# A change to a kernel

A Trainium2 kernel in raw Bass. Each change is traced through the code before it is run; then its result is given, and at the end why.

## The inputs

From the reference program:

~~~python
D_MODEL = 1024
BATCH = 1
SEQ = 512
DEPTH = 2
DEC_BATCH = 8
DEC_SEQ = 16
PAST_LEN = 256
CHUNK = 64
Q_BLOCK = 128
EPS = 1e-6
FOX_HEADS = 6
FOX_DIM = 64
FOX_W = FOX_HEADS * FOX_DIM
DSA_HEADS = 4
DSA_DIM = 64
DSA_W = DSA_HEADS * DSA_DIM
IDX_HEADS = 8
IDX_DIM = 32
TOPK_MAX = 256
MLA_HEADS = 6
MLA_Q_LORA = 256
MLA_KV_LORA = 128
MLA_NOPE = 64
MLA_ROPE = 32
MLA_V = 64
MLA_W = MLA_HEADS * MLA_V
ROPE_THETA = 10000.0
REL_BUCKETS = 32
REL_MAX_DIST = 128
D_FF = -(-8 * D_MODEL // (3 * 256)) * 256
IN_SPLITS = (FOX_W, FOX_W, FOX_W, FOX_HEADS,
             DSA_W, DSA_DIM, DSA_DIM, IDX_HEADS * IDX_DIM, IDX_DIM, IDX_HEADS,
             MLA_Q_LORA, MLA_KV_LORA, MLA_ROPE)
D_IN = sum(IN_SPLITS)
kernel_name = 'hybrid_streaming_encoder_step'
~~~

The reference program's inputs, by name, type and shape:

~~~text
x_prompt: float32 [1, 512, 1024]
x_sample: float32 [8, 16, 1024]
cache_fox_k: float32 [2, 8, 256, 6, 64]
cache_fox_v: float32 [2, 8, 256, 6, 64]
cache_fox_logf: float32 [2, 8, 256, 6]
cache_dsa_k: float32 [2, 8, 256, 64]
cache_dsa_v: float32 [2, 8, 256, 64]
cache_idx_k: float32 [2, 8, 256, 32]
cache_mla_ckv: float32 [2, 8, 256, 128]
cache_mla_kpe: float32 [2, 8, 256, 32]
rel_bias: float32 [32, 4]
norm_mix: float32 [2, 1024]
w_in: float32 [2, 1024, 2254]
fox_gq: float32 [2, 64]
fox_gk: float32 [2, 64]
fox_bf: float32 [2, 6]
dsa_gq: float32 [2, 64]
dsa_gk: float32 [2, 64]
idx_gk: float32 [2, 32]
mla_gqa: float32 [2, 256]
mla_wqb: float32 [2, 256, 576]
mla_gqn: float32 [2, 64]
mla_gqr: float32 [2, 32]
mla_gkv: float32 [2, 128]
mla_gkr: float32 [2, 32]
mla_wkvb: float32 [2, 128, 768]
mla_gkn: float32 [2, 64]
w_fox_out: float32 [2, 384, 1024]
w_dsa_out: float32 [2, 256, 1024]
w_mla_out: float32 [2, 384, 1024]
w_gate: float32 [2, 1024, 3072]
w_o: float32 [2, 1024, 1024]
norm_ffn: float32 [2, 1024]
w_ffn_in: float32 [2, 1024, 5632]
w_ffn_out: float32 [2, 2816, 1024]
~~~

## The kernel

This version passes the check below. Parts that the changes do not touch are left out, as marked.

~~~python
from contextlib import ExitStack
import concourse.bass as bass
from concourse import mybir
F32 = mybir.dt.float32
F32R = mybir.dt.float32r
BF16 = mybir.dt.bfloat16
ALU = mybir.AluOpType
ACT = mybir.ActivationFunctionType
AX = mybir.AxisListType
P = 128
D, DEPTH, SEQ, DECB, DECT, PAST = 1024, 2, 512, 8, 16, 256
FH, DH, MH, IH = 6, 4, 6, 8
HD, IDM, ROPE = 64, 32, 32
QL, KVL = 256, 128
DFF = 2816
TT = (SEQ + DECB * DECT) // P
PT_TILES = SEQ // P
NTOK = TT * P
HALF = NTOK // 2
KD = D // P
MD = HD + ROPE
EPS = 1e-6
K_PROMPT = min(256, SEQ // 4)
K_SAMPLE = min(256, (PAST + DECT) // 4)
PAD = -K_SAMPLE % 8
NEG, FILL, PICKED, PICK_AT, HUGE = -1e30, -3.0e38, -3.3e38, -3.2e38, 3.0e38
IDX_SCALE = float(IDM) ** -0.5 * float(IH) ** -0.5
GROUPS = [(1158, 384), (1542, 296), (0, 384), (384, 384), (768, 390), (1838, 416)]
FF_GROUPS = [8, 8, 6]
C_IN = 0
C_GATE = C_IN + 4 * len(GROUPS)
C_O = C_GATE + 4 * KD
C_FF = C_O + 8
CHUNKS = C_FF + sum(3 * k for k in FF_GROUPS)
CONST = {}
# ... lines 36 to 40 left out
NCONST = _at
MASK = {}
# ... lines 43 to 46 left out
NMASK = _at
GAIN = {}
# ... lines 49 to 53 left out
NGAIN = _at
FOX_ITEMS = [("fox", h, t) for h in range(FH) for t in range(PT_TILES)] + [("foxs", None, b) for b in range(DECB)]
MLA_ITEMS = [("mla", h, t) for h in range(MH) for t in range(PT_TILES)] + [("mlas", None, b) for b in range(DECB)]
DSA_ITEMS = [("dsa", h, t) for t in range(PT_TILES) for h in range(DH)] + [("dsas", None, b) for b in range(DECB)]
I_FOX, I_MLA, I_DSA = 0, len(FOX_ITEMS), len(FOX_ITEMS) + len(MLA_ITEMS)
ALL_ITEMS = FOX_ITEMS + MLA_ITEMS + DSA_ITEMS
N_ITEMS = len(ALL_ITEMS)
I_FOXS, I_MLAS, I_DSAS = I_MLA - DECB, I_DSA - DECB, N_ITEMS - DECB
IX_JOBS = [(t, h) for t in range(PT_TILES - 1, 0, -1) for h in range(IH)]
PICKS = [("s", r, r == (K_SAMPLE + PAD) // 8 - 1) for r in range((K_SAMPLE + PAD) // 8)] \
    + [(t, r, r == K_PROMPT // 8 - 1) for t in range(PT_TILES - 1, 0, -1) for r in range(K_PROMPT // 8)]
SIDE = [[] for _ in range(N_ITEMS + 4)]
# ... lines 66 to 85 left out
_ORDER = ("index_sum", "mlas_values", "mla_turn", "mlas_turn", "mla_norm", "mlas_norm", "mla_expand", "mlas_keys", "mla_latent",
# ... lines 87 to 89 left out
_JOBS_OF = {"mlas_values": 2, "mla_turn": 4, "mlas_turn": 2, "mla_expand": 4, "mlas_keys": 2, "mla_latent": 1,
            "mlas_latent": 1, "foxs": 3, "dsas_turn": 1, "index": 1}
JOB, JOBS = {}, 0
DSA_ORDER = [TT - 1] + list(range(PT_TILES))
# ... lines 94 to 99 left out
ROOT, ROOT_WIDTHS = {}, []
# ... lines 101 to 106 left out
RSLOT = 4
class Signal:
    def __init__(self, sem, per_layer=0, credit=0):
        self.sem, self.per_layer, self.credit = sem, per_layer, credit
    def at(self, layer, n):
        return layer * self.per_layer + (self.credit + n)
def build_program(nc, io):
    ctx = ExitStack()
    with ctx:
        def sig(name, per_layer=0, credit=0):
            return Signal(ctx.enter_context(nc.semaphore(name)), per_layer, credit)
        top = [704]
        def take(nbytes):
            at = top[0]
            top[0] += (nbytes + 31) // 32 * 32
            return at
        def place(name, shape, off, dt=F32):
            return nc.alloc_sbuf_tensor_at(name, shape, dt, offset=off)
# ... lines 125 to 180 left out
        x_sb = place("x_sb", [P, TT, D], r_x)
# ... lines 182 to 282 left out
        eps = place("eps", [P, 1], r_sm + 224)
        def cst(name, a=0, b=None, rows=P):
            at, w = CONST[name]
            return consts[0:rows, at + a:at + (w if b is None else b)]
        def msk(name, a=0, b=None, rows=P):
            at, w = MASK[name]
            return masks[0:rows, at + a:at + (w if b is None else b)]
        def gn(name):
            at, w = GAIN[name]
            return gains[:, at:at + w]
        ps = ctx.enter_context(nc.psum_tensor("ps", [P, 8, 512], F32))
        ident = cst("ident")
        STORED = 16 * TT
        chunk_landed = [sig(f"chunk_landed{k}", 16 * CHUNKS // 2) for k in range(2)]
        hi_made, lo_made, w_used = sig("hi_made", CHUNKS), sig("lo_made", CHUNKS, 2), sig("w_used", CHUNKS, 2)
# ... lines 298 to 306 left out
        tile_done, proj_out = sig("tile_done", row_groups * (TT - 1)), sig("proj_out", len(GROUPS) * TT)
        x_added = sig("x_added", (2 + 2 * len(FF_GROUPS)) * TT, TT)
# ... lines 309 to 330 left out
        def rows_bcast(ap, n):
            return bass.AP(tensor=ap.tensor, offset=ap.offset, ap=[list(ap.ap[0]), [0, n]] + [list(x) for x in ap.ap[1:]])
        def cols_bcast(ap, n):
            return bass.AP(tensor=ap.tensor, offset=ap.offset, ap=[list(x) for x in ap.ap] + [[0, n]])
        def stepped(ap, step, n):
            return bass.AP(tensor=ap.tensor, offset=ap.offset, ap=[list(ap.ap[0]), [step, n], list(ap.ap[-1])])
        def item_shape(i):
            kind, h, t = ALL_ITEMS[i]
            rows = {"foxs": 96, "mlas": 96, "dsas": DH * DECT}.get(kind, P)
            blocks = t + 1 if rows == P else PAST // P + 1
            return kind, h, t, rows, blocks, blocks * P
        def output_parts(i):
            kind, h, t, rows, _, _ = item_shape(i)
            bank = 4 + i % 2
            if rows == P:
                r = slice(HD * (h % 2), HD * (h % 2) + HD)
                return [(r, h // 2, slice(t * P, (t + 1) * P), ps[r, bank, 0:P])]
            pairs = rows // 32
            cols = slice(SEQ + DECT * t, SEQ + DECT * t + DECT)
            return [(slice(HD * e, HD * e + HD), slice(0, pairs), cols,
                     stepped(ps[HD * e:HD * e + HD, bank, DECT * e:DECT * e + DECT], 2 * DECT, pairs)) for e in range(2)]
        SCALE = {"fox": HD ** -0.5, "mla": MD ** -0.5, "dsa": HD ** -0.5}
# ... lines 353 to 356 left out
        def out_rows(name, layer, t):
            if t < PT_TILES:
                a = io["p_" + name]
                return a[layer, 0, t * P:(t + 1) * P]
            a = io["s_" + name]
            return a.rearrange("l b s h d -> l (b s) h d")[layer] if len(a.shape) == 5 else a.rearrange("l b s d -> l (b s) d")[layer]
        def norm_bank(q, j):
            return 2 + j % 3 if q else 6 + j % 2
        block = ctx.enter_context(nc.Block())
        def own_wait(eng, tick):
            eng.sem_inc(tick.sem, 1)
        @block.sync
        def _(sp):
            sp.dma_start(onehot[:, :], io["onehot"]).then_inc(tab_in.sem, 16)
            sp.dma_start(relb[:, :, :], io["rel_bias"]).then_inc(tab_in.sem, 16)
            for t in range(TT):
                sp.dma_start(x_sb[:, t, :], x_rows[t]).then_inc(x0_in.sem, 16)
            sp.dma_start(gnorm[:, :], io["norms"][0].partition_broadcast(P)).then_inc(gnorm_in.sem, 16)
            sp.dma_start(consts[:, :], io["consts"]).then_inc(const_in.sem, 16)
            for L in range(DEPTH):
                def chunk(c, slot, width=1024, layer=L):
                    sp.wait_ge(lo_made.sem, lo_made.at(layer, c - 1))
                    own_wait(sp, sp_tick)
                    sp.dma_start(raw[slot][:, 0:width], io["weights"][layer, c, :, 0:width]).then_inc(chunk_landed[slot].sem, 16)
                def store_x():
                    for t in range(TT):
                        sp.dma_start(y_rows[t], x_sb[:, t, :]).then_inc(y_out.sem, 16)
                if L == 0:
                    chunk(0, 0, 2 * GROUPS[0][1])
# ... lines 386 to 393 left out
                def past(name, b):
                    return io["cache_" + name][L, b].rearrange("(j p) n -> p j n", p=P)
                def all_past(name):
                    return io["cache_" + name][L].rearrange("b (j p) n -> p b j n", p=P)
# ... lines 398 to 482 left out
                for t in range(TT):
                    sp.dma_start(x_sb[:, t, :], y_rows[t]).then_inc(x_in.sem, 16)
                with sp.Fori(0, (C_O - C_GATE) // 2) as i:
                    for k in range(2):
# ... lines 487 to 497 left out
                if L + 1 < DEPTH:
                    chunk(0, 0, 2 * GROUPS[0][1], L + 1)
                    chunk(1, 1, 2 * GROUPS[0][1], L + 1)
                sp.wait_ge(x_added.sem, x_added.at(L, 8 * TT))
                own_wait(sp, sp_tick)
                store_x()
# ... lines 504 to 508 left out
        def _(pe):
            pe.sem_inc(w_used.sem, w_used.credit)
            pe.wait_ge(tab_in.sem, 32)
            for h in range(DH):
                for half in range(2):
                    mm = pe.matmul(ps[:, 2 * h + half, 0:HALF], relb[:, h, :], onehot[:, half * HALF:(half + 1) * HALF], start=True, stop=True)
            mm.then_inc(tab_done.sem, 1)
            pe.wait_ge(const_in.sem, 16)
            w_of = lambda slot: ((w_hi[slot], 0), (w_hi[slot], 1), (w_lo[slot], 0))
            for L in range(DEPTH):
                def norm_transposes(q, t):
                    pe.wait_ge(ln_xn.sem, ln_xn.at(L, TT * q + t + 1))
                    for half in range(2):
                        j = 2 * t + half
                        if j >= 3 - (q == 0):
                            pe.wait_ge(ln_lo.sem, ln_lo.at(L, 2 * TT * q + j - 1 - q))
                        for k in range(4):
                            last = pe.transpose(ps[:, norm_bank(q, j), k * P:(k + 1) * P],
                                                xn[:, t % 2, (4 * half + k) * P:(4 * half + k + 1) * P], ident)
                        last.then_inc(ln_tr.sem, 1)
                def row_chunk(c, slot, width, x_pair, k0, first, last, bank0, bank_free):
                    pe.wait_ge(lo_made.sem, lo_made.at(L, c + 1))
                    for t in range(TT):
                        if first:
                            bank_free(t)
                        for kk in range(2):
                            for n, (w, x) in enumerate(w_of(slot)):
                                mm = pe.matmul(ps[:, (bank0 + t) % 8, 0:width], x_pair[x][:, k0 + kk, t * P:(t + 1) * P],
                                               w[:, kk * width:(kk + 1) * width],
                                               start=first and kk == 0 and n == 0, stop=last and kk == 1 and n == 2)
                        if last and t < TT - 1:
                            mm.then_inc(tile_done.sem, 1)
                    mm.then_inc(w_used.sem, 1)
                h_pair, mix_pair, act_pair = (h_hi, h_lo), (mix_hi, mix_lo), (act_hi, act_lo)
                def column_tile(pair, slot, w0, nk, x_pair):
                    for kk in range(nk):
                        for n, (w, x) in enumerate(w_of(slot)):
                            for half in range(2):
                                mm = pe.matmul(ps[:, 2 * pair + half, 0:HALF],
                                               w[:, (w0 + kk) * P:(w0 + kk + 1) * P],
                                               x_pair[x][:, kk, half * HALF:(half + 1) * HALF],
                                               start=kk == 0 and n == 0, stop=kk == nk - 1 and n == 2)
                    return mm
                norm_transposes(0, 0)
                norm_transposes(0, 1)
                def proj_bank_free(n):
                    if n < TT:
                        if n + 2 < TT:
                            norm_transposes(0, n + 2)
                        pe.wait_ge(ln_lo.sem, ln_lo.at(L, 2 * n + 2))
                    if n >= 8:
                        pe.wait_ge(proj_out.sem, proj_out.at(L, n - 7))
# ... lines 561 to 564 left out
                def bank_of(j):
                    if j >= 2:
                        pe.wait_ge(tp_out.sem, tp_out.at(L, j - 1))
                    return 6 + j % 2
                def moved(j):
                    pe.wait_ge(tp_out.sem, tp_out.at(L, j))
                    own_wait(pe, pe_tick)
                def transposes(j, blocks):
                    bank = bank_of(j)
                    own_wait(pe, pe_tick)
                    for n, src in enumerate(blocks):
                        rows, cols = src.shape[0], src.shape[-1]
                        last = pe.transpose(ps[0:cols, bank, n * P:n * P + rows], src, cst("ident", 0, rows, rows))
                    last.then_inc(tp_done.sem, 1)
                def block(a, n):
                    return bass.AP(tensor=a.tensor, offset=a.offset + n * P, ap=[list(a.ap[0]), [1, P]])
                def scores(i):
# ... lines 582 to 621 left out
                    else:
# ... lines 623 to 629 left out
                        mm = pe.matmul(out, msk("rsel", HD * t, HD * (t + 1)), pen_streams[:, :], start=False, stop=True)
                    mm.then_inc(it_scores.sem, 1)
                def turn(i):
                    _, _, _, rows, blocks, _ = item_shape(i)
                    pe.wait_ge(it_norm.sem, it_norm.at(L, i + 1))
                    if i:
                        pe.wait_ge(it_pt.sem, it_pt.at(L, i))
                    if rows < 96:
                        own_wait(pe, pe_tick)
                    for j in range(blocks):
                        last = pe.transpose(ps[:, 3, j * P:j * P + rows], probs[0:rows, i % 3, j * P:(j + 1) * P],
                                            cst("ident", 0, rows, rows))
                    last.then_inc(it_tr.sem, 1)
                def values(i):
# ... lines 644 to 664 left out
                    if kind in ("foxs", "mlas"):
                        for pair in range(FH // 2):
                            for j in range(blocks):
# ... lines 668 to 671 left out
                                mm = pe.matmul(ps[:, bank, 32 * pair:32 * pair + 32], v, pt[:, j * P + 32 * pair:j * P + 32 * pair + 32],
                                               start=j == 0, stop=j == blocks - 1)
                    mm.then_inc(it_pv.sem, 1)
                def beside(kind, n):
                    if (kind, n) not in JOB:
# ... lines 677 to 696 left out
                    if kind == "mla_expand":
                        moved(JOB["mla_latent", n] + 1)
                        for half in range(2):
                            bank = bank_of(j + half)
                            for k in range(2):
                                mm = pe.matmul(ps[:, bank, 0:288], ct[:, s, k, :], wqb[:, k, 288 * half:288 * half + 288],
                                               start=k == 0, stop=k == 1)
                            mm.then_inc(tp_done.sem, 1)
                        for half in range(2):
                            bank = bank_of(j + 2 + half)
# ... lines 707 to 739 left out
                pe.wait_ge(masks_made.sem, 1)
                pe.wait_ge(proj_out.sem, proj_out.at(L, TT * (len(GROUPS) - 1)))
                pe.wait_ge(dsa_ready.sem, dsa_ready.at(L, TT))
                for t in DSA_ORDER:
# ... lines 744 to 771 left out
                for s in range(DECB + 2):
# ... lines 773 to 777 left out
                    if 1 <= s <= DECB:
# ... lines 779 to 782 left out
                        else:
                            pe.wait_ge(proj_out.sem, proj_out.at(L, TT * len(GROUPS)))
                        pe.matmul(ps[:, b % 2, 0:PAST], zi[:, b % 2, :], iktb[:, b % 2, :], start=True, stop=False)
                        pe.matmul(ps[:, b % 2, PAST:PAST + P], zi[:, b % 2, :], xt[:, 3, SEQ:NTOK], start=False, stop=True).then_inc(ix_done.sem, 1)
                    if s >= 2:
                        b = s - 2
# ... lines 789 to 811 left out
                with pe.Fori(0, KD // 2) as i:
                    for r in range(2):
                        n, p0 = 2 * i + r, 2 * r
                        c = C_GATE + 4 * n
                        G, Y = (p0 % 4, (p0 + 1) % 4, (p0 + 1) % 4), ((p0 + 2) % 4, (p0 + 3) % 4, p0 % 4)
                        for k in range(2):
                            pe.wait_ge(lo_made.sem, lo_made.at(L, c + k + 1))
                            pe.wait_ge(y_used.sem, y_used.at(L, 3 * n + k - 2))
                            column_tile(G[k], k, 0, KD, h_pair).then_inc(w_used.sem, 1)
                        pe.wait_ge(lo_made.sem, lo_made.at(L, c + 3))
                        pe.wait_ge(y_used.sem, y_used.at(L, 3 * n))
                        column_tile(Y[0], 0, 0, 3, at_fox).then_inc(y_done.sem, 1)
                        pe.wait_ge(gate_ready.sem, gate_ready.at(L, 3 * n))
                        column_tile(Y[1], 0, 3, 2, at_dsa).then_inc(y_done.sem, 1)
                        pe.wait_ge(gate_ready.sem, gate_ready.at(L, 3 * n + 1))
                        column_tile(Y[2], 0, 5, 3, at_mla).then_inc(w_used.sem, 1)
                        pe.wait_ge(lo_made.sem, lo_made.at(L, c + 4))
                        pe.wait_ge(gate_ready.sem, gate_ready.at(L, 3 * n + 2))
                        column_tile(G[2], 1, 0, KD, h_pair).then_inc(w_used.sem, 1)
                def mix_bank_free(n):
                    if n in (0, 2, 4):
                        pe.wait_ge(y_used.sem, y_used.at(L, 3 * KD - 2 + n // 2))
                    if n == 6:
                        pe.wait_ge(gate_ready.sem, gate_ready.at(L, 3 * KD))
                    if n >= 8:
                        pe.wait_ge(x_added.sem, x_added.at(L, n - 7))
                for og in range(2):
                    for k in range(4):
                        if og == 0:
                            pe.wait_ge(mix_ready.sem, mix_ready.at(L, 2 * k + 2))
                        row_chunk(C_O + 4 * og + k, k % 2, 512, mix_pair, 2 * k, k == 0, k == 3, TT * og,
                                  lambda t: mix_bank_free(TT * og + t))
                for t in range(TT):
                    norm_transposes(1, t)
                pe.wait_ge(ln_lo.sem, ln_lo.at(L, 4 * TT))
                c0, j0 = C_FF, 0
                for q, nk in enumerate(FF_GROUPS):
                    added = 2 * TT * (q + 1)
                    own_wait(pe, pe_tick)
                    with pe.Fori(0, nk // 2) as i:
                        for r in range(2):
                            c, jg = c0 + 4 * i + 2 * r, j0 + 2 * i + r
                            for u, used in ((0, silu_ready), (1, act_ready)):
                                pe.wait_ge(lo_made.sem, lo_made.at(L, c + u + 1))
                                pe.wait_ge(used.sem, used.at(L, jg - 1))
                                if q:
                                    pe.wait_ge(x_added.sem, x_added.at(L, added - 6 + 2 * (2 * r + u)))
                                column_tile((q + 2 * r + u) % 4, u, 0, KD, h_pair).then_inc(w_used.sem, 1)
                    c0, j0 = c0 + 2 * nk, j0 + nk
                    def act_bank_free(n):
                        if n == 0:
                            pe.wait_ge(act_ready.sem, act_ready.at(L, j0 - 1))
                        if n == 4:
                            pe.wait_ge(silu_ready.sem, silu_ready.at(L, j0))
                        if n >= 8:
                            pe.wait_ge(x_added.sem, x_added.at(L, added + n - 7))
                    for og in range(2):
                        for k in range(nk // 2):
# ... lines 870 to 876 left out
        def _(act):
            def copy(dst, src, scale=1.0):
                return act.activation(dst, src, ACT.Copy, scale=scale)
# ... lines 880 to 882 left out
            for L in range(DEPTH):
                def hi(c, slot, width=1024):
                    act.wait_ge(chunk_landed[slot].sem, chunk_landed[slot].at(L, 16 * landed_count(c, slot)))
                    act.wait_ge(w_used.sem, w_used.at(L, c - 1))
                    copy(w_hi[slot][:, 0:width], raw[slot][:, 0:width]).then_inc(hi_made.sem, 1)
                def landed_count(c, slot):
                    return (c - slot) // 2 + 1 if isinstance(c, int) else c_half[0]
                c_half = [None]
                def hi_loop(half, c, slot):
                    c_half[0] = half + 1
                    hi(c, slot)
                def norm_hi(q):
                    def mean_square(t):
                        if q or L:
                            act.wait_ge(x_added.sem, x_added.at(L, TT + t + 1 if q else t + 1 - TT))
                        if t:
                            act.wait_ge(ln_sum.sem, ln_sum.at(L, TT * q + t))
                        act.activation(x_squares[:, :], x_sb[:, t, :], ACT.Square, scale=D ** -0.5,
                                       accum_out=lnss[:, t:t + 1]).then_inc(ln_sum.sem, 1)
                    for t in range(3):
                        mean_square(t)
                    for j in range(2 * TT):
                        act.wait_ge(ln_tr.sem, ln_tr.at(L, 2 * TT * q + j + 1))
                        t, half = j // 2, j % 2
                        copy(h_hi[:, 4 * half:4 * half + 4, t * P:(t + 1) * P],
                             ps[:, norm_bank(q, j), :].rearrange("p (k n) -> p k n", k=4)).then_inc(ln_hi.sem, 1)
                        if half and t + 3 < TT:
                            mean_square(t + 3)
                        if q == 0 and j == 3:
                            hi(1, 1, 2 * GROUPS[0][1])
                hi(0, 0, 2 * GROUPS[0][1])
                norm_hi(0)
                if L == 0:
                    act.wait_ge(masks_in.sem, 16)
                    copy(masks[:, :], masks_f32[:, :]).then_inc(masks_made.sem, 1)
                act.wait_ge(y_out.sem, y_out.at(L, 0))
                proj = [lambda t: p_d[:, t, :], lambda t: p_i[:, t, :], lambda t: p_qk[:, t, 0:384],
                        lambda t: p_qk[:, t, 384:768], lambda t: p_v[:, t, :], lambda t: p_m[:, t, :]]
                for g, (_, width) in enumerate(GROUPS):
                    for k in range(4):
                        c = 4 * g + k + 1
# ... lines 924 to 930 left out
                    for t in range(TT):
                        if t < TT - 1:
                            act.wait_ge(tile_done.sem, tile_done.at(L, 4 * g + t + 1))
                        else:
                            act.wait_ge(w_used.sem, w_used.at(L, 4 * g + 4))
                        copy(proj[g](t), ps[:, (TT * g + t) % 8, 0:width]).then_inc(proj_out.sem, 1)
                def move(j, make):
                    act.wait_ge(tp_done.sem, tp_done.at(L, j + 1))
                    make(ps[:, 6 + j % 2, :]).then_inc(tp_out.sem, 1)
                def heads_out(dst, n, kd, t, h0, scale=1.0):
                    return lambda b: copy(dst[0:kd, h0:h0 + n, t * P:t * P + P], b[0:kd, 0:n * P].rearrange("p (h c) -> p h c", h=n), scale)
                def as_blocks(b, n, rows=P):
                    return b[0:rows, 0:n * P].rearrange("p (k c) -> p k c", k=n)
                def exp(i):
                    kind, h, t, rows, blocks, width = item_shape(i)
                    s = i % 3
                    act.wait_ge(it_max.sem, it_max.at(L, i + 1))
                    if i >= 3:
                        act.wait_ge(it_tr.sem, it_tr.at(L, i - 2))
                    src = probs if kind[0:3] == "dsa" else ps
                    act.activation(probs[0:rows, s, 0:width], src[0:rows, s, 0:width], ACT.Exp, bias=mx[0:rows, s, 1:2],
                                   accum_out=mx[0:rows, s, 2:3]).then_inc(it_exp.sem, 1)
                def turned_out(i):
                    _, _, _, rows, blocks, _ = item_shape(i)
                    act.wait_ge(it_tr.sem, it_tr.at(L, i + 1))
                    if i >= 2:
                        act.wait_ge(it_pv.sem, it_pv.at(L, i - 1))
                    view = lambda a: a.rearrange("p (j r) -> p j r", r=P)[:, :, 0:rows]
                    copy(view(probs_t[:, i % 2, 0:blocks * P]), view(ps[:, 3, 0:blocks * P])).then_inc(it_pt.sem, 1)
                def normalise(i):
                    _, _, _, rows, blocks, width = item_shape(i)
                    act.wait_ge(it_sum.sem, it_sum.at(L, i + 1))
                    p = probs[0:rows, i % 3, 0:width]
                    copy(p, p, mx[0:rows, i % 3, 3:4]).then_inc(it_norm.sem, 1)
                def outputs_hi(i):
                    kind = item_shape(i)[0][0:3]
                    if i == 0:
                        act.wait_ge(store_fox.sem, store_fox.at(L, 3 * STORED))
                    if i == I_MLA:
                        act.wait_ge(store_mla.sem, store_mla.at(L, 2 * STORED))
                    act.wait_ge(it_pv.sem, it_pv.at(L, i + 1))
                    a_hi = {"fox": at_fox, "mla": at_mla, "dsa": at_dsa}[kind][0]
                    for r, pairs, cols, src in output_parts(i):
                        last = copy(a_hi[r, pairs, cols], src)
                    last.then_inc(it_hi.sem, 1)
                def beside(kind, n):
# ... lines 977 to 992 left out
                    if kind == "mla_expand":
                        act.wait_ge(sq_sum.sem, sq_sum.at(L, ROOT[kind, n]))
                        if n == 0:
                            act.wait_ge(ix_used.sem, ix_used.at(L, len(IX_JOBS)))
                            act.wait_ge(store_fox.sem, store_fox.at(L, 3 * STORED))
                        for half in range(2):
                            def q_parts(b):
                                copy(qa[:, s, 3 * half:3 * half + 3, :], b[:, 0:288].rearrange("p (h c) -> p h c", h=3))
                                return act.activation(sq_a[:, 288 * half:288 * half + 288], b[:, 0:288], ACT.Square)
                            move(j + half, q_parts)
                        def k_parts(b):
                            copy(ka[:, s, :, 0:HD], b[:, 0:384].rearrange("p (h c) -> p h c", h=MH))
                            return act.activation(sq_b[:, :], b[:, 0:384], ACT.Square)
# ... lines 1006 to 1017 left out
                        def new_keys(b):
                            copy(kn_mla[:, :, :], as_blocks(b, 3))
                            return copy(rope_new[:, :], b[0:ROPE, 384:512])
# ... lines 1021 to 1026 left out
                            def k_parts(b):
                                copy(k_mlas[:, s, m, :], b[:, 0:384])
                                return act.activation((sq_a, sq_b)[m][:, 0:384], b[:, 0:384], ACT.Square)
# ... lines 1030 to 1034 left out
                            def keys(b):
                                copy(ktbm[:, s, :, m * P:(m + 1) * P], as_blocks(b, 3))
                                return copy(rope_past[:, s, m * P:(m + 1) * P], b[0:ROPE, 384:512])
# ... lines 1038 to 1048 left out
                def gate_sums(b):
                    copy(fk_aug[:, :, :, HD], b[:, 0:PT_TILES * FH].rearrange("p (t h) -> p t h", t=PT_TILES), -1.0)
                    return copy(gate_new[:, :], b[0:FH, P:2 * P], -1.0)
                move(JOB["gate_sums", 0], gate_sums)
                move(JOB["weights", 0], lambda b: copy(w8[:, :], b[:, 0:DECB]))
                def fox_moves(t):
                    j = JOB["fox", t]
                    if t < PT_TILES:
                        move(j, heads_out(qt, 4, HD, t, 0, gcol[0:HD, 0:1]))
                        move(j + 1, heads_out(qt, 2, HD, t, 4, gcol[0:HD, 0:1]))
                        move(j + 2, heads_out(kt, 4, HD + 1, t, 0))
                        move(j + 3, heads_out(kt, 2, HD + 1, t, 4))
                    else:
                        move(j, lambda b: copy(qn_fox[:, :, :], as_blocks(b, 3), gcol[:, 0:1]))
                        move(j + 1, lambda b: copy(kn_fox[:, :, :], as_blocks(b, 3)))
# ... lines 1064 to 1087 left out
                act.wait_ge(it_out.sem, it_out.at(L, N_ITEMS))
                with act.Fori(0, KD // 2) as i:
                    for r in range(2):
                        n, c, half = 2 * i + r, C_GATE + 8 * i + 4 * r, C_GATE // 2 + 4 * i + 2 * r
                        for k in range(4):
                            hi_loop(half + (k + 1) // 2, c + k + 1, (k + 1) % 2)
                            if k != 2:
                                g = {0: 0, 1: 1, 3: 2}[k]
                                act.wait_ge(w_used.sem, w_used.at(L, c + k + 1))
                                act.wait_ge(y_used.sem, y_used.at(L, 3 * n + g - 2))
                                pair = {0: 2 * r, 1: 2 * r + 1, 3: 2 * r + 1}[k]
                                act.activation(halves(sg[:, g, :]), two(pair), ACT.Sigmoid).then_inc(gate_ready.sem, 1)
                with act.Fori(0, 2) as og:
                    for k in range(4):
                        hi_loop(C_O // 2 + 2 * og + (k + 1) // 2, C_O + 4 * og + k + 1, (k + 1) % 2)
                norm_hi(1)
                c0, j0 = C_FF, 0
                for q, nk in enumerate(FF_GROUPS):
                    with act.Fori(0, nk // 2) as i:
                        for r in range(2):
                            c, jg, half = c0 + 4 * i + 2 * r, j0 + 2 * i + r, c0 // 2 + 2 * i + r
                            hi_loop(half, c + 1, 1)
                            act.wait_ge(w_used.sem, w_used.at(L, c + 1))
                            act.wait_ge(act_ready.sem, act_ready.at(L, jg - 1))
                            act.activation(halves(sg[:, r, :]), two((q + 2 * r) % 4), ACT.Silu).then_inc(silu_ready.sem, 1)
                            hi_loop(half + 1, c + 2, 0)
                    c0, j0 = c0 + 2 * nk, j0 + nk
                    if nk // 2 % 2 == 0:
# ... lines 1116 to 1123 left out
        def _(pool):
# ... lines 1125 to 1128 left out
            for L in range(DEPTH):
                if L:
                    pool.wait_ge(w_used.sem, w_used.at(L, 0))
                pool.memset(wz[:, :, :], 0.0)
                pool.drain()
# ... lines 1134 to 1139 left out
                def norm_roots(q):
                    for t in range(TT):
                        pool.wait_ge(ln_sum.sem, ln_sum.at(L, TT * q + t + 1))
                        pool.tensor_tensor(lnss[:, t:t + 1], lnss[:, t:t + 1], eps[:, 0:1], ALU.add)
                        pool.drain()
                        pool.tensor_tensor(lnr[:, t:t + 1], lnss[:, t:t + 1], mhalf[:, 0:1], ALU.pow).then_inc(ln_root.sem, 1)
                norm_roots(0)
                for n, width in enumerate(ROOT_WIDTHS):
                    if n == 2 * TT:
                        pool.wait_ge(w_used.sem, w_used.at(L, C_GATE))
                        pool.wait_ge(h_saved.sem, h_saved.at(L, 32 * KD))
                        own_wait(pool, pool_tick)
# ... lines 1152 to 1163 left out
        def _(dve):
# ... lines 1165 to 1171 left out
            dve.wait_ge(const_made.sem, 1)
            for L in range(DEPTH):
                def step(ins):
                    dve.drain()
                    return ins
                def lo(c, slot, width=1024):
                    dve.wait_ge(hi_made.sem, hi_made.at(L, c + 1))
                    dve.tensor_tensor(w_lo[slot][:, 0:width], raw[slot][:, 0:width],
                                                   w_hi[slot][:, 0:width].bitcast(F32), ALU.subtract).then_inc(lo_made.sem, 1)
                def norm(q):
                    def rest(t):
                        for half in range(2):
                            j = 2 * t + half
                            dve.wait_ge(ln_hi.sem, ln_hi.at(L, 2 * TT * q + j + 1))
                            dst = slice(4 * half, 4 * half + 4), slice(t * P, (t + 1) * P)
                            dve.tensor_tensor(h_lo[:, dst[0], dst[1]], ps[:, norm_bank(q, j), :].rearrange("p (k n) -> p k n", k=4),
                                                         h_hi[:, dst[0], dst[1]].bitcast(F32), ALU.subtract).then_inc(ln_lo.sem, 1)
                    dve.wait_ge(gnorm_in.sem, gnorm_in.at(L, 16 * (q + 1)))
                    for t in range(TT):
                        dve.wait_ge(ln_root.sem, ln_root.at(L, TT * q + t + 1))
                        if t >= 2:
                            dve.wait_ge(ln_tr.sem, ln_tr.at(L, 2 * TT * q + 2 * t - 2))
                        dve.scalar_tensor_tensor(xn[:, t % 2, :], x_sb[:, t, :], lnr[:, t:t + 1], gnorm[:, :], ALU.mult, ALU.mult).then_inc(ln_xn.sem, 1)
                        if t:
                            rest(t - 1)
                    rest(TT - 1)
                lo(0, 0, 2 * GROUPS[0][1])
                norm(0)
                def mul(dst, a, b):
                    return dve.tensor_tensor(dst, a, b, ALU.mult)
                def roots_of(part, spans):
                    for a, b, k in spans:
                        v = ssq[:, ROOT[part] % RSLOT, a:b]
                        last = dve.tensor_scalar(v, v, k, EPS, ALU.mult, ALU.add)
                    last.then_inc(sq_sum.sem, 1)
                def sums_of(part, a, src, d):
                    n = src.shape[-1] // d
                    return dve.tensor_reduce(ssq[:, ROOT[part] % RSLOT, a:a + n], src.rearrange("p (h d) -> p h d", d=d), AX.X, ALU.add)
                def root_of(part, a, b):
                    return rsq[:, ROOT[part] % RSLOT, a:b]
                def rooted(part):
                    dve.wait_ge(sq_root.sem, sq_root.at(L, ROOT[part] + 1))
                def rope(dst, src, n, t):
                    a, b = ropet[:, 0, 0:n, :], ropet[:, 1, 0:n, :]
                    half = ROPE // 2
                    mul(a, src, rows_bcast(cst("cos", ROPE * t, ROPE * t + ROPE), n))
                    mul(b[:, :, 0:half], src[:, :, half:ROPE], rows_bcast(cst("sin", ROPE * t, ROPE * t + half), n))
                    step(mul(b[:, :, half:ROPE], src[:, :, 0:half], rows_bcast(cst("sin", ROPE * t + half, ROPE * t + ROPE), n)))
                    return dve.tensor_tensor(dst, a, b, ALU.add)
                def dsa_sums(t):
                    if t == 0:
                        dve.wait_ge(proj_out.sem, proj_out.at(L, 2 * TT))
                    mul(sq_a[:, 0:320], p_d[:, t, 0:320], p_d[:, t, 0:320])
                    step(mul(sq_a[:, 320:352], p_i[:, t, 256:288], p_i[:, t, 256:288]))
                    sums_of(("dsa", t), 0, sq_a[:, 0:320], HD)
                    step(sums_of(("dsa", t), 5, sq_a[:, 320:352], IDM))
                    roots_of(("dsa", t), [(0, 5, 1.0 / HD), (5, 6, 1.0 / IDM)])
                def dsa_norm(t):
                    rooted(("dsa", t))
                    q = p_d[:, t, 0:256].rearrange("p (h d) -> p h d", d=HD)
                    mul(q, q, cols_bcast(root_of(("dsa", t), 0, 4), HD))
                    k, ik, iw = p_d[:, t, 256:320], p_i[:, t, 256:288], p_i[:, t, 288:296]
                    dve.scalar_tensor_tensor(k, k, root_of(("dsa", t), 4, 5), gn("dgk"), ALU.mult, ALU.mult)
                    dve.tensor_scalar(iw, iw, IDX_SCALE, None, ALU.mult)
                    step(dve.scalar_tensor_tensor(ik, ik, root_of(("dsa", t), 5, 6), gn("igk"), ALU.mult, ALU.mult))
                    dve.tensor_copy(bkrep[:, t, :, :], rows_bcast(k, 2))
                    step(dve.tensor_copy(ikrep[:, t, :, :], rows_bcast(ik, 4))).then_inc(dsa_ready.sem, 1)
                def fox_sums(t):
                    if t == 0:
                        dve.wait_ge(proj_out.sem, proj_out.at(L, 4 * TT))
                    mul(sq_a[:, 0:384], p_qk[:, t, 0:384], p_qk[:, t, 0:384])
                    step(mul(sq_b[:, :], p_qk[:, t, 384:768], p_qk[:, t, 384:768]))
                    sums_of(("fox", t), 0, sq_a[:, 0:384], HD)
                    step(sums_of(("fox", t), FH, sq_b[:, :], HD))
                    roots_of(("fox", t), [(0, 12, 1.0 / HD)])
                def fox_norm(t):
                    rooted(("fox", t))
                    qk = p_qk[:, t, :].rearrange("p (h d) -> p h d", d=HD)
                    step(mul(qk, qk, cols_bcast(root_of(("fox", t), 0, 2 * FH), HD)))
                LATENT = ((0, QL, "gqa"), (QL, QL + KVL, "gkv"), (QL + KVL, QL + KVL + ROPE, "gkr"))
                def latent_sums(t):
                    if t == 0:
                        dve.wait_ge(proj_out.sem, proj_out.at(L, 6 * TT))
                    for n, (a, b, g) in enumerate(LATENT):
                        last = dve.tensor_tensor_reduce(sq_a[:, a:b], p_m[:, t, a:b], p_m[:, t, a:b], 1.0 / (b - a), EPS,
                                                        ALU.mult, ALU.add, ssq[:, ROOT["latent", t] % RSLOT, n:n + 1])
                    step(last.then_inc(sq_sum.sem, 1))
                def latent_norm(t):
                    rooted(("latent", t))
                    for n, (a, b, g) in enumerate(LATENT):
                        last = dve.scalar_tensor_tensor(p_m[:, t, a:b], p_m[:, t, a:b], root_of(("latent", t), n, n + 1), gn(g), ALU.mult, ALU.mult)
                    step(last)
                    rope(kpe[:, t:t + 1, :], p_m[:, t:t + 1, QL + KVL:QL + KVL + ROPE], 1, t).then_inc(latent_ready.sem, 1)
                    dve.drain()
# ... lines 1266 to 1285 left out
                dve.scalar_tensor_tensor(logf[:, :, :], z, 0.0, lf_t[:, 3], ALU.min, ALU.subtract).then_inc(lf_log.sem, 1)
                dve.wait_ge(w_used.sem, w_used.at(L, C_GATE))
                dve.wait_ge(h_saved.sem, h_saved.at(L, 32 * KD))
                for t in range(TT):
# ... lines 1290 to 1318 left out
                dve.tensor_copy(sdec[:, PAD:PAD + PAST], ps[:, 5, 0:PAST])
                step(dve.tensor_tensor(sdec[:, PAD + PAST:PAD + PAST + P], ps[:, 5, PAST:PAST + P], cst("fdec"), ALU.add)).then_inc(sdec_made.sem, 1)
                def maxima(i):
                    kind, h, t, rows, blocks, width = item_shape(i)
# ... lines 1323 to 1333 left out
                    if kind == "dsa" and t:
                        step(dve.tensor_tensor_reduce(src, src, pen[:, t - 1, 0:width], 1.0, -HUGE, ALU.add, ALU.max, mx[0:rows, s, 0:1]))
                        dve.tensor_scalar(mx[0:rows, s, 1:2], mx[0:rows, s, 0:1], -1.0, None, ALU.mult).then_inc(it_max.sem, 1)
                    else:
                        dve.tensor_reduce(mx[0:rows, s, 1:2], src, AX.X, ALU.max, negate=True).then_inc(it_max.sem, 1)
                def reciprocal(i):
                    rows = item_shape(i)[3]
                    dve.wait_ge(it_exp.sem, it_exp.at(L, i + 1))
                    dve.reciprocal(mx[0:rows, i % 3, 3:4], mx[0:rows, i % 3, 2:3]).then_inc(it_sum.sem, 1)
                def outputs(i):
                    kind, h, t, rows, blocks, _ = item_shape(i)
                    dve.wait_ge(it_hi.sem, it_hi.at(L, i + 1))
                    a_hi, a_lo = {"fox": at_fox, "mla": at_mla, "dsa": at_dsa}[kind[0:3]]
                    for r, pairs, cols, src in output_parts(i):
                        last = dve.tensor_tensor(a_lo[r, pairs, cols], src, a_hi[r, pairs, cols].bitcast(F32), ALU.subtract)
                    last.then_inc(it_out.sem, 1)
                def own_queries(dst, src, b):
                    for e in range(2):
                        r = slice(HD * e, HD * e + HD)
                        pairs = src.shape[1]
                        last = dve.tensor_copy(stepped(dst[r, DECT * e:DECT * e + DECT], 96 + 2 * DECT if pairs == 3 else 2 * DECT, pairs),
                                               src[r, :, SEQ + DECT * b - (NTOK - src.shape[2]):SEQ + DECT * b - (NTOK - src.shape[2]) + DECT])
                    return last
                def beside(kind, n):
                    s = n % 2
                    if kind == "index_sum":
                        t, h = IX_JOBS[n]
                        w = (t + 1) * P
                        acc, scale = pen[:, t - 1, 0:w], p_i[:, t, 288 + h:289 + h]
                        dve.wait_ge(tp_out.sem, tp_out.at(L, JOB["index", n] + 1))
                        if h == 0:
                            last = dve.tensor_scalar(acc, relu[:, s, 0:w], scale, None, ALU.mult)
# ... lines 1366 to 1443 left out
                with dve.Fori(0, KD // 2) as i:
                    for r in range(2):
# ... lines 1446 to 1458 left out
                        dve.wait_ge(gate_ready.sem, gate_ready.at(L, 3 * n + 3))
                        dve.wait_ge(w_used.sem, w_used.at(L, c + 3))
                        mul(halves(term), halves(sg[:, 2, :]), two(2 * r % 4)).then_inc(y_used.sem, 1)
                        dve.wait_ge(y_used.sem, y_used.at(L, 3 * n + 3))
                        dve.tensor_tensor(acc, acc, term, ALU.add)
                        dve.drain()
                        dve.tensor_copy(mix_hi[:, n, :], acc)
                        dve.drain()
                        dve.tensor_tensor(mix_lo[:, n, :], acc, mix_hi[:, n, :].bitcast(F32), ALU.subtract).then_inc(mix_ready.sem, 1)
                def add_rows(og, index, c, bank0):
                    for t in range(TT):
                        if t < TT - 1:
                            dve.wait_ge(tile_done.sem, tile_done.at(L, index + t + 1))
                        else:
                            dve.wait_ge(w_used.sem, w_used.at(L, c + 1))
                        x = x_sb[:, t, bass.ds(og * 512, 512)]
                        dve.tensor_tensor(x, x, ps[:, (bank0 + t) % 8, :], ALU.add).then_inc(x_added.sem, 1)
                dve.wait_ge(x_in.sem, x_in.at(L, 16 * TT))
                own_wait(dve, dve_tick)
                for og in range(2):
                    for k in range(4):
                        lo(C_O + 4 * og + k + 1, (k + 1) % 2)
                    add_rows(og, 4 * len(GROUPS) + 4 * og, C_O + 4 * og + 3, TT * og)
                norm(1)
                c0, j0, d0 = C_FF, 0, 4 * len(GROUPS) + 8
                for q, nk in enumerate(FF_GROUPS):
                    with dve.Fori(0, nk // 2) as i:
                        for r in range(2):
                            c, j = c0 + 4 * i + 2 * r, 2 * i + r
                            lo(c + 1, 1)
                            lo(c + 2, 0)
                            dve.wait_ge(silu_ready.sem, silu_ready.at(L, j0 + j + 1))
                            dve.wait_ge(w_used.sem, w_used.at(L, c + 2))
                            mul(halves(ff_act[:, :]), halves(sg[:, r, :]), two((q + 2 * r + 1) % 4))
                            dve.drain()
# ... lines 1494 to 1503 left out
                    c0, d0 = c0 + nk, d0 + 8
                dve.wait_ge(x_added.sem, x_added.at(L, 8 * TT))
def shape_constants():
    import numpy as np
# ... lines 1508 to 1512 left out
    pos = np.concatenate([np.arange(SEQ), PAST + np.tile(np.arange(DECT), DECB)]).reshape(TT, P)
# ... lines 1514 to 1539 left out
    def rows(c0, mat, widths):
        k = mat.shape[1] // (2 * P)
        for a, width in widths:
            for n in range(k):
                part = mat[:, 2 * P * n:2 * P * (n + 1), a:a + width].reshape(DEPTH, 2, P, width)
                w[:, c0, :, 0:2 * width] = part.transpose(0, 2, 1, 3).reshape(DEPTH, P, 2 * width)
                c0 += 1
    def column(c, mat, n):
        w[:, c] = mat[:, :, P * n:P * (n + 1)].reshape(DEPTH, KD, P, P).transpose(0, 2, 1, 3).reshape(DEPTH, P, 1024)
# ... lines 1549 to 1567 left out
OUTPUTS = [("y_prompt", (1, SEQ, D)), ("y_sample", (DECB, DECT, D))] + [
# ... lines 1569 to 1572 left out
def kernel(**inputs):
# ... lines 1574 to 1593 left out
    io = {n: nc.dram_tensor(f"in_{n}", a.shape, F32, kind="ExternalInput").ap() for n, a in arrays.items()}
    for n, shape in OUTPUTS:
        io[n] = nc.dram_tensor(f"out_{n}", shape, F32, kind="ExternalOutput").ap()
    io["bias_rows"] = nc.dram_tensor("bias_rows", (DH, P, NTOK), F32, kind="Internal").ap()
    io["h_parts"] = nc.dram_tensor("h_parts", (2, P, KD, NTOK), F32, kind="Internal").ap()
# ... lines 1599 to 1602 left out
~~~

## The check

Each version is built for the chip and then run in the instruction-level simulator with its race detector on. The run must end, and the outputs must be finite and agree with the reference within bounds. A version can fail by a data race, a semaphore race, a deadlock, NaN or inf, wrong values, a read of memory that it has not written, or a refusal by the build. The simulator fills memory that was never written with NaN and refuses most reads of bytes that still belong to an earlier tile. The race detector takes semaphore waits and drains, with what follows from them, as order. Queue order serves between TensorE's matmuls and transposes, except in the row-tile case below; on another engine it does not order a compute instruction's write after an earlier compute instruction's read, whatever the distance. It also counts as data races, when nothing orders them, two engines on one PSUM bank and 32-partition quadrant, reads included; two matmuls from different row tiles of one tiling mode into one bank and quadrant; and two Pool instructions in which different Q7 cores both read or both write the same 16 partitions, the cores being counted from each operand's start partition. A wait on an engine's compute instruction covers its earlier compute instructions. Most reads of SBUF or PSUM bytes last written under another tensor's name are refused, padding included.

## Change 1, to the kernel above

~~~diff
--- before.py
+++ after.py
@@ -539,6 +539,21 @@
                         if last and t < TT - 1:
                             mm.then_inc(tile_done.sem, 1)
                     mm.then_inc(w_used.sem, 1)
+                def row_chunk_pair(c, width, x_pair, k0, bank0, between):
+                    for slot in range(2):
+                        pe.wait_ge(lo_made.sem, lo_made.at(L, c + slot + 1))
+                    for t in range(TT):
+                        between(t)
+                        for slot in range(2):
+                            for kk in range(2):
+                                for n, (w, x) in enumerate(w_of(slot)):
+                                    mm = pe.matmul(ps[:, (bank0 + t) % 8, 0:width], x_pair[x][:, k0 + 2 * slot + kk, t * P:(t + 1) * P],
+                                                   w[:, kk * width:(kk + 1) * width],
+                                                   start=False, stop=slot == 1 and kk == 1 and n == 2)
+                            if t == TT - 1:
+                                mm.then_inc(w_used.sem, 1)
+                        if t < TT - 1:
+                            mm.then_inc(tile_done.sem, 1)
                 h_pair, mix_pair, act_pair = (h_hi, h_lo), (mix_hi, mix_lo), (act_hi, act_lo)
                 def column_tile(pair, slot, w0, nk, x_pair):
                     for kk in range(nk):
@@ -836,12 +851,16 @@
                     if n >= 8:
                         pe.wait_ge(x_added.sem, x_added.at(L, n - 7))
                 for og in range(2):
-                    for k in range(4):
+                    for k in range(4 - 2 * og):
                         if og == 0:
                             pe.wait_ge(mix_ready.sem, mix_ready.at(L, 2 * k + 2))
                         row_chunk(C_O + 4 * og + k, k % 2, 512, mix_pair, 2 * k, k == 0, k == 3, TT * og,
                                   lambda t: mix_bank_free(TT * og + t))
-                for t in range(TT):
+                def norm_between(t):
+                    if t >= 3:
+                        norm_transposes(1, t - 3)
+                row_chunk_pair(C_O + 6, 512, mix_pair, 4, TT, norm_between)
+                for t in range(2, TT):
                     norm_transposes(1, t)
                 pe.wait_ge(ln_lo.sem, ln_lo.at(L, 4 * TT))
                 c0, j0 = C_FF, 0
@@ -901,6 +920,8 @@
                                        accum_out=lnss[:, t:t + 1]).then_inc(ln_sum.sem, 1)
                     for t in range(3):
                         mean_square(t)
+                    if q:
+                        hi(C_FF, 0)
                     for j in range(2 * TT):
                         act.wait_ge(ln_tr.sem, ln_tr.at(L, 2 * TT * q + j + 1))
                         t, half = j // 2, j % 2
@@ -1097,9 +1118,8 @@
                                 act.wait_ge(y_used.sem, y_used.at(L, 3 * n + g - 2))
                                 pair = {0: 2 * r, 1: 2 * r + 1, 3: 2 * r + 1}[k]
                                 act.activation(halves(sg[:, g, :]), two(pair), ACT.Sigmoid).then_inc(gate_ready.sem, 1)
-                with act.Fori(0, 2) as og:
-                    for k in range(4):
-                        hi_loop(C_O // 2 + 2 * og + (k + 1) // 2, C_O + 4 * og + k + 1, (k + 1) % 2)
+                for c in range(C_O + 1, C_FF):
+                    hi(c, c % 2)
                 norm_hi(1)
                 c0, j0 = C_FF, 0
                 for q, nk in enumerate(FF_GROUPS):
@@ -1178,7 +1198,7 @@
                     dve.wait_ge(hi_made.sem, hi_made.at(L, c + 1))
                     dve.tensor_tensor(w_lo[slot][:, 0:width], raw[slot][:, 0:width],
                                                    w_hi[slot][:, 0:width].bitcast(F32), ALU.subtract).then_inc(lo_made.sem, 1)
-                def norm(q):
+                def norm(q, added=None):
                     def rest(t):
                         for half in range(2):
                             j = 2 * t + half
@@ -1187,11 +1207,18 @@
                             dve.tensor_tensor(h_lo[:, dst[0], dst[1]], ps[:, norm_bank(q, j), :].rearrange("p (k n) -> p k n", k=4),
                                                          h_hi[:, dst[0], dst[1]].bitcast(F32), ALU.subtract).then_inc(ln_lo.sem, 1)
                     dve.wait_ge(gnorm_in.sem, gnorm_in.at(L, 16 * (q + 1)))
+                    if q:
+                        for t in range(3):
+                            added(t)
                     for t in range(TT):
                         dve.wait_ge(ln_root.sem, ln_root.at(L, TT * q + t + 1))
                         if t >= 2:
                             dve.wait_ge(ln_tr.sem, ln_tr.at(L, 2 * TT * q + 2 * t - 2))
                         dve.scalar_tensor_tensor(xn[:, t % 2, :], x_sb[:, t, :], lnr[:, t:t + 1], gnorm[:, :], ALU.mult, ALU.mult).then_inc(ln_xn.sem, 1)
+                        if q and t + 3 < TT:
+                            added(t + 3)
+                        if q and t == 2:
+                            lo(C_FF, 0)
                         if t:
                             rest(t - 1)
                     rest(TT - 1)
@@ -1465,21 +1492,24 @@
                         dve.tensor_copy(mix_hi[:, n, :], acc)
                         dve.drain()
                         dve.tensor_tensor(mix_lo[:, n, :], acc, mix_hi[:, n, :].bitcast(F32), ALU.subtract).then_inc(mix_ready.sem, 1)
+                def add_row(og, index, c, bank0, t):
+                    if t < TT - 1:
+                        dve.wait_ge(tile_done.sem, tile_done.at(L, index + t + 1))
+                    else:
+                        dve.wait_ge(w_used.sem, w_used.at(L, c + 1))
+                    x = x_sb[:, t, bass.ds(og * 512, 512)]
+                    dve.tensor_tensor(x, x, ps[:, (bank0 + t) % 8, :], ALU.add).then_inc(x_added.sem, 1)
                 def add_rows(og, index, c, bank0):
                     for t in range(TT):
-                        if t < TT - 1:
-                            dve.wait_ge(tile_done.sem, tile_done.at(L, index + t + 1))
-                        else:
-                            dve.wait_ge(w_used.sem, w_used.at(L, c + 1))
-                        x = x_sb[:, t, bass.ds(og * 512, 512)]
-                        dve.tensor_tensor(x, x, ps[:, (bank0 + t) % 8, :], ALU.add).then_inc(x_added.sem, 1)
+                        add_row(og, index, c, bank0, t)
                 dve.wait_ge(x_in.sem, x_in.at(L, 16 * TT))
                 own_wait(dve, dve_tick)
-                for og in range(2):
-                    for k in range(4):
-                        lo(C_O + 4 * og + k + 1, (k + 1) % 2)
-                    add_rows(og, 4 * len(GROUPS) + 4 * og, C_O + 4 * og + 3, TT * og)
-                norm(1)
+                for k in range(4):
+                    lo(C_O + k + 1, (k + 1) % 2)
+                add_rows(0, 4 * len(GROUPS), C_O + 3, 0)
+                for c in range(C_O + 5, C_FF):
+                    lo(c, c % 2)
+                norm(1, lambda t: add_row(1, 4 * len(GROUPS) + 4, C_O + 7, TT, t))
                 c0, j0, d0 = C_FF, 0, 4 * len(GROUPS) + 8
                 for q, nk in enumerate(FF_GROUPS):
                     with dve.Fori(0, nk // 2) as i:
~~~

### Trace

1. Hunks in order.
 - PE gains `row_chunk_pair`: two weight chunks per row tile, `start=False`, with `between(t)` run first. It touches ps banks `(bank0 + t) % 8`, tile_done, w_used and lo_made.
 - The PE output projection now runs `range(4 - 2 * og)` single chunks, then `row_chunk_pair(C_O + 6, 512, mix_pair, 4, TT, norm_between)`. `norm_between` issues `norm_transposes(1, t - 3)` for t >= 3, and the remaining transposes are `range(2, TT)`.
 - ACT `norm_hi`: `if q: hi(C_FF, 0)` between the three first mean squares and the copy loop.
 - ACT: the Fori over og becomes a static `hi(c, c % 2)` for C_O+1 to C_FF-1.
 - DVE `norm(q, added)`: `added(0..2)` first, then `added(t + 3)` after each xn, and `lo(C_FF, 0)` at t == 2.
 - DVE: `add_row` is split out; `lo` for C_O+1..C_O+4, add_rows(0), `lo` for C_O+5..C_FF-1, then norm(1).

2. Constants. TT = (512 + 128) / 128 = 5. GROUPS has 6 entries, so C_GATE = 24, C_O = 24 + 32 = 56 and C_FF = 64. Chunks 62 and 63 form the pair; 62 is even (slot 0), 63 is odd (slot 1), which agrees with `w_of(slot)`. The k index is `4 + 2 * slot + kk`, giving 4..7, as chunks k = 2 and 3 of og 1 had.

3. Do the static `hi` calls keep the landed count? For c = 57 the old form gave c_half = 28 + 1 = 29; the new gives (57 - 1)//2 + 1 = 29. For c = 58 both give 30. Chunk 64 moves into `norm_hi(1)` and is still converted once. On DVE the `lo` set is 57..60, 61..63, then 64, each once and in order. Counts agree.

4. Do increments of the pair agree with those removed? Old chunks 62 and 63 gave one w_used each, plus four tile_done from the last. New: at t = 4, slot 0 increments once and slot 1 once; at t = 0..3 one tile_done follows slot 1. Totals are unchanged. The stop flag falls on slot 1, kk 1, n 2 only. The start flag fell on chunk 60, so accumulation in each bank continues properly.

5. Could the early transposes clear an open group? og 1 uses banks (5 + t) % 8 = 5, 6, 7, 0, 1. `norm_bank(1, j)` is 2 + j % 3, that is 2, 3, 4. The Trainium skill's PSUM page says a clearing matmul acts on its own 2 KiB bank only, and the banks are disjoint. Banks 2 to 4 were read by add_rows(0), which precedes the xn whose ln_xn the transposes wait for. That closes it.

6. Now the pair and norm(1) run together. PE waits lo_made for 62 and 63; DVE does lo(61), lo(62), lo(63) before norm(1), so these can be met. PE t = 0, 1, 2 have an empty `between`; tile_done rises three times. DVE `added(0..2)` waits exactly those three, and x_added reaches TT + 3 in the layer. ACT's mean_square(0..2) wait for TT + 1, TT + 2 and TT + 3, so ln_sum proceeds and the roots can follow.

7. DVE loop t = 0: the ln_root wait, then xn slot 0, ln_xn. Then `added(3)`, since 0 + 3 < 5: it waits the tile_done of tile 3. PE t = 3 first calls `norm_transposes(1, 0)`: it waits ln_xn for TT + 1, just given; j = 0 and 1 are below 3, so there is no ln_lo wait. The transposes run, then tile 3's matmuls, then tile_done. `added(3)` passes.

8. DVE loop t = 1: ln_root, xn slot 1, ln_xn for TT + 2. Then `if q and t + 3 < TT: added(t + 3)` is `added(4)`, placed before `if t: rest(t - 1)`. For t = 4 `add_row` takes the else branch: `dve.wait_ge(w_used.sem, w_used.at(L, c + 1))` with c = C_O + 7 = 63, so w_used at 64: chunk 63 must be fully used. DVE stands there until PE's tile 4 is finished.

9. PE t = 4: `between(4)` calls `norm_transposes(1, 1)` before any tile 4 matmul. It waits ln_xn for TT + 2, which is met. Half 0 is j = 2: no wait. Half 1 is j = 3: the condition `j >= 3 - (q == 0)` is 3 >= 3, true. So PE runs `pe.wait_ge(ln_lo.sem, ln_lo.at(L, 2 * TT * q + j - 1 - q))`, with 10 + 3 - 1 - 1 = 11. The tenth increment in the layer is the last of norm(0); the eleventh is the first `ln_lo` of rest(0) in norm(1).

10. Can rest(0) have been issued? In norm(1) its only call is at t = 1, after `added(4)`. `added(4)` waits for w_used 64, which comes from PE's tile 4 matmuls, which come after the ln_lo 11 wait. DVE waits for PE and PE waits for DVE. Could credit soften it? w_used has credit 2, included in `at` and supplied by `pe.sem_inc(w_used.sem, w_used.credit)`, so 64 still means 64 used chunks; hi(2) waiting at(1) for chunk 0 shows the same meaning. ln_lo's own declaration is left out, but norm(0)'s bank wait `2 * n + 2` and the final `4 * TT` treat `at(L, n)` as n increments in the layer. The cycle stands.

11. A second cycle through ACT: after mean_square(2) it does `hi(C_FF, 0)`, whose wait is `w_used.at(L, c - 1)` = 63, meaning chunk 62 used. That increment comes at t == TT - 1, slot 0, again behind PE's ln_lo 11 wait. The j = 0 copy that gives ln_hi 11, which rest(0) needs, is queued behind this `hi` on ACT. So even without step 8, PE, ACT and DVE would hold each other.

12. Remaining places. chunk 64's load waits lo_made for 63 chunks, which DVE supplies before norm(1). xn slot 0 is rewritten at t = 2 only after ln_tr, unaffected. x_squares and xn are now written while the pair still reads mix_hi and mix_lo; their placements are in left out lines, so an overlap there is not guessed at.

13. Weighing. The index, chunk and bank bookkeeping hold. Steps 8 to 11 give waits that no other increment can meet, in the first layer, on every schedule, before any output is written from the result. The forecast is a hang: PE in `norm_transposes(1, 1)` at ln_lo, DVE in `added(4)` at w_used, ACT in `hi(C_FF, 0)`. A race from unseen placement is only possible and ranks below.

Verdict before the run: it deadlocks (chance of passing: 3 in 100).

### Result

The version deadlocked.

~~~text
DeadlockException: Deadlock detected!
simulate(): machine quiescent with 44 timeline(s) still parked — deadlock:
  core 0 I-13326: parked on SemWait { wait: SyncWait { sync_type: semaphore, id: 104, ant_name: Some("w_used"), wait_mode: sem_ge_imm, wait_value: Some(65), wait_reg: None }, receive_overhead_ns: 8 }
  core 0 I-15774: parked on SemWait { wait: SyncWait { sync_type: semaphore, id: 120, ant_name: Some("ln_sum"), wait_mode: sem_ge_imm, wait_value: Some(9), wait_reg: None }, receive_overhead_ns: 35 }
  core 0 I-17656: parked on SemWait { wait: SyncWait { sync_type: semaphore, id: 104, ant_name: Some("w_used"), wait_mode: sem_ge_imm, wait_value: Some(66), wait_reg: None }, receive_overhead_ns: 7 }
  core 0 I-4807: parked on SemWait { wait: SyncWait { sync_type: semaphore, id: 125, ant_name: Some("ln_lo"), wait_mode: sem_ge_imm, wait_value: Some(11), wait_reg: None }, receive_overhead_ns: 29 }
[cut]
~~~

## Trying a fix

Steps 8 to 11 found it. The parked waits are PE's ln_lo 11, DVE's w_used 66 (64 plus credit 2) and ACT's w_used 65 (63 plus 2); Pool's ln_sum 9 follows. The repair must put rest(0) before added(4), and ACT's first copies before hi(C_FF, 0).

~~~diff
--- before.py
+++ after.py
@@ -921,6 +921,4 @@
                     for t in range(3):
                         mean_square(t)
-                    if q:
-                        hi(C_FF, 0)
                     for j in range(2 * TT):
                         act.wait_ge(ln_tr.sem, ln_tr.at(L, 2 * TT * q + j + 1))
@@ -932,4 +930,6 @@
                         if q == 0 and j == 3:
                             hi(1, 1, 2 * GROUPS[0][1])
+                        if q and j == 3:
+                            hi(C_FF, 0)
                 hi(0, 0, 2 * GROUPS[0][1])
                 norm_hi(0)
@@ -1216,10 +1216,10 @@
                             dve.wait_ge(ln_tr.sem, ln_tr.at(L, 2 * TT * q + 2 * t - 2))
                         dve.scalar_tensor_tensor(xn[:, t % 2, :], x_sb[:, t, :], lnr[:, t:t + 1], gnorm[:, :], ALU.mult, ALU.mult).then_inc(ln_xn.sem, 1)
+                        if t:
+                            rest(t - 1)
                         if q and t + 3 < TT:
                             added(t + 3)
                         if q and t == 2:
                             lo(C_FF, 0)
-                        if t:
-                            rest(t - 1)
                     rest(TT - 1)
                 lo(0, 0, 2 * GROUPS[0][1])
~~~

ACT copies j = 0 and 1 need only norm_transposes(1, 0), so rest(0) supplies ln_lo 11 and PE reaches tile 4. Then added(4), mean_square(4) and hi(C_FF, 0) can pass, and lo(C_FF, 0) follows. Conversion order and counts stay. The main risk is that xn or x_squares may share bytes with mix_hi or mix_lo, which the pair still reads; their placement is not printed. Chance of passing: 66 in 100.

The patched version passed the check.

The run confirms that both cycles are gone, with no race or wrong value behind them in the simulator; the patched version was not run on a chip. It cures the fault and keeps both hoisted transposes. What it gives up is issue order: `added(4)` queues behind `rest(0)`, `lo(C_FF, 0)` behind `rest(1)`, and `hi(C_FF, 0)` behind four copies and the last two mean squares. The cause's "The repair must put rest(0) before added(4)" is too strong: hoisting only `norm_transposes(1, 0)` on PE would also break both cycles.

## Why change 1 failed

The deciding rule comes from the code: each engine stops at its wait, and here only instructions behind those waits make the increments. The Trainium skill's page on debugging hangs names unsatisfiable semaphore waits as a cause of hangs, so a chip would hang too (not run).

In the passing kernel the same `ln_lo` wait stood after every chunk 63 matmul, with add_rows finished before norm(1) on DVE.

The trace in hindsight. Steps 8 to 10 decided it and hold, and step 11 found the second cycle, through ACT; the patched version touches both. Step 10 inferred ln_lo's credit from its uses, its declaration being left out; the printed wait value confirms a credit of 0. Step 12 left open whether x_squares or xn overlaps mix_hi and mix_lo. The patched version passes with those writes still made beside the pair, so in this check they touch no bytes that the pair still reads.

To carry over. When transposes are moved between the matmuls of a still open projection, list for each hoisted wait the instructions on the other engines that supply it, directly or through further waits, and check that none is queued behind a wait for a chunk that the projection finishes only after the hoisted wait.
